# A change to a kernel

A Trainium2 kernel in Tile. Each change is traced through the code before it is run; then its result is given, and at the end why.

## The inputs

From the reference program:

~~~python
D_MODEL = 2048
BATCH = 1
SEQ = 512
DEPTH = 1
CHUNK = 64
N_META = 16
PAD_LEAD = CHUNK - N_META
EPS = 1e-6
SSD_HEADS = 32
SSD_HEAD_DIM = 64
D_SSD = SSD_HEADS * SSD_HEAD_DIM
SSD_GROUPS = 8
SSD_HEADS_PER_GROUP = SSD_HEADS // SSD_GROUPS
D_STATE = 128
CONV_WIDTH = 4
D_CONV = D_SSD + 2 * SSD_GROUPS * D_STATE
ATT_Q_HEADS = 16
ATT_KV_HEADS = 4
ATT_REP = ATT_Q_HEADS // ATT_KV_HEADS
ATT_HEAD_DIM = 64
D_ATT = ATT_Q_HEADS * ATT_HEAD_DIM
D_KV = ATT_KV_HEADS * ATT_HEAD_DIM
WINDOW = 128
WINDOW_CHUNKS = WINDOW // CHUNK
BAND = (WINDOW_CHUNKS + 1) * CHUNK
ROPE_THETA = 10000.0
D_MIX = D_SSD + D_ATT
D_IN_PROJ = D_SSD + D_CONV + SSD_HEADS + D_ATT + 2 * D_KV + D_ATT
kernel_name = "hymba_ssd_swa_sink_streaming_layer"
_drawn_inputs = setup_inputs
def setup_inputs(seed: int = 0) -> dict:
    key = jax.random.key(seed)
    ks = jax.random.split(key, 14)
    f32 = jnp.float32
    x = jax.random.normal(ks[0], (BATCH, SEQ, D_MODEL), f32)
    meta_tokens = jax.random.normal(ks[1], (N_META, D_MODEL), f32)
    norm_pre_w = 1.0 + 0.01 * jax.random.normal(ks[2], (DEPTH, D_MODEL), f32)
    w_in = jax.random.normal(ks[3], (DEPTH, D_MODEL, D_IN_PROJ), f32) * D_MODEL ** -0.5
    conv_w = jax.random.normal(ks[4], (DEPTH, CONV_WIDTH, D_CONV), f32) * CONV_WIDTH ** -0.5
    conv_b = 0.02 * jax.random.normal(ks[5], (DEPTH, D_CONV), f32)
    dt0 = jnp.exp(jax.random.uniform(ks[6], (DEPTH, SSD_HEADS), f32,
                                     minval=math.log(1e-3), maxval=math.log(1e-1)))
    dt_bias = dt0 + jnp.log(-jnp.expm1(-dt0))
    a_log = jnp.log(jax.random.uniform(ks[7], (DEPTH, SSD_HEADS), f32, minval=1.0, maxval=16.0))
    d_skip = 1.0 + 0.01 * jax.random.normal(ks[8], (DEPTH, SSD_HEADS), f32)
    ssd_norm_w = 1.0 + 0.01 * jax.random.normal(ks[9], (DEPTH, D_SSD), f32)
    attn_sinks = 0.5 * jax.random.normal(ks[10], (DEPTH, ATT_Q_HEADS), f32)
    w_out = jax.random.normal(ks[11], (DEPTH, D_MIX, D_MODEL), f32) * D_MIX ** -0.5
    norm_post_w = 1.0 + 0.01 * jax.random.normal(ks[12], (DEPTH, D_MODEL), f32)
    return {"x": x, "meta_tokens": meta_tokens, "norm_pre_w": norm_pre_w, "w_in": w_in,
            "conv_w": conv_w, "conv_b": conv_b, "dt_bias": dt_bias, "a_log": a_log,
            "d_skip": d_skip, "ssd_norm_w": ssd_norm_w, "attn_sinks": attn_sinks,
            "w_out": w_out, "norm_post_w": norm_post_w}
def setup_inputs(seed=0):
    import zlib
    import numpy as np
    out = dict(_drawn_inputs(seed))
    spreads = {}
    factors = {'norm_pre_w': 5.152,
     'd_skip': 64.0,
     'ssd_norm_w': 63.424,
     'attn_sinks': 8.0,
     'norm_post_w': 46.9,
     'conv_b': 8.0}
    for name, (base, spread) in spreads.items():
        noise = np.random.default_rng([zlib.crc32(name.encode()), seed]).standard_normal(out[name].shape)
        drawn = base * np.exp(spread * noise) if base else spread * noise
        out[name] = __import__('jax').numpy.asarray(drawn.astype(out[name].dtype))
    for name, factor in factors.items():
        out[name] = (out[name] * factor).astype(out[name].dtype)
    return out
~~~

## The kernel

This version passes the check below.

~~~python
from contextlib import ExitStack
import concourse.bass as bass
import concourse.tile as tile
from concourse import mybir
from concourse._compat import with_exitstack
F32 = mybir.dt.float32
F32R = mybir.dt.float32r
AF = mybir.ActivationFunctionType
ALU = mybir.AluOpType
AX = mybir.AxisListType
PSUM = bass.MemoryType.PSUM
DRAM = bass.MemoryType.DRAM
P = 128
D = 2048
NM = 16
S = 512
T = NM + S
NKT = D // P
NT = S // P
HB = NM + 256
NH = 32
EPS = 1e-6
N_TILES = 68
NKO = 24
NST = 2
KH = NKO // 2
X_ROW = 576
C_ID, C_UC, C_MID, C_MSK, C_UM = 0, 128, 256, 384, 512
C_COS, C_SIN = 528, 528 + T
C_TOT = 528 + 2 * T
P_CW, P_CB, P_NW, P_DS, P_SK, P_DTB, P_AL = 0, 128, 160, 176, 192, 200, 232
P_TOT = 264
PM_X, PM_W, PM_TOT = 128, 384, 640
GROUP = [[("x", 0), ("z", 0), ("x", 1), ("z", 1)]] * 7 + [[("x", 0), ("x", 1), ("z", 0), ("z", 1)]]
@with_exitstack
def hybrid_layer(ctx, tc, x, pre, npre, w_in, w_dt, par, w_out, npost, cst, out):
    nc = tc.nc
    def sb(name, bufs=1, **kw):
        return tc.tile_pool(name=name, bufs=bufs, **kw)
    cpool = ctx.enter_context(sb("consts"))
    wpool = ctx.enter_context(sb("weights"))
    mapool = ctx.enter_context(sb("mix_att"))
    pj = ctx.enter_context(tc.tile_pool(name="pj", bufs=4, space=PSUM))
    wk = ctx.enter_context(tc.tile_pool(name="wk", bufs=4, space=PSUM))
    dpool = ctx.enter_context(tc.tile_pool(name="dram", bufs=1, space=DRAM))
    gap = ctx.enter_context(sb("gap", side="right"))
    gap.tile([P, 72], F32, name="gap")
    xpool = tc.alloc_tile_pool(name="xT", bufs=1)
    vpool = tc.alloc_tile_pool(name="conv", bufs=1)
    def bank(pool, name):
        return pool.tile([P, 512], F32, tag="b", name=name)
    ident = cpool.tile([P, P], F32, name="ident")
    nc.sync.dma_start(ident, cst[:, C_ID:C_ID + P])
    kc = cpool.tile([P, C_COS - C_UC], F32, name="kc")
    pr = cpool.tile([P, P_TOT], F32, name="pr")
    cw = pr[:, P_CW:P_CW + P].rearrange("p (a b) -> p a b", b=4)
    cb = cpool.tile([P, 32], F32, name="cb")
    hw = cpool.tile([P, 16], F32, name="hw")
    epsc = cpool.tile([P, 1], F32, name="epsc")
    nc.vector.memset(epsc, EPS)
    clock = [0.0]
    tasks = []
    def wake():
        while True:
            due = [t for t in tasks if t[0] <= clock[0]]
            if not due:
                return
            t = min(due, key=lambda v: v[0])
            tasks.remove(t)
            step(t[1])
    def step(gen):
        try:
            d = next(gen)
            tasks.append((clock[0] + d, gen))
        except StopIteration:
            pass
    def spawn(gen, delay=0.0):
        tasks.append((clock[0] + delay, gen))
    def tick(us):
        clock[0] += us
        wake()
    def pe(us):
        clock[0] += us
    NCI = 2 * N_TILES
    NCH = NCI + 7 * KH
    wsum = dpool.tile([4, 2, KH // 2, P, 1024], F32, name="wsum")
    def w_block(rows, cols):
        return w_out[2 * cols:2 * cols + 2, rows * KH // 2:(rows + 1) * KH // 2]
    W_SRC = [w_block(0, 0), wsum[1], w_block(1, 0), wsum[0], wsum[2], w_block(1, 1), wsum[3]]
    staged, ready = {}, {}
    pools = {}
    nload, nsplit = [0], [0]
    def load(upto):
        while nload[0] < min(upto, NCH):
            n = nload[0]
            if n % 4 > 1 and "o" in pools:
                st = pools["o"].tile([P, 1024], F32, tag="st", bufs=2, name=f"st{n}")
            else:
                st = wpool.tile([P, 1024], F32, tag="st", bufs=NST, name=f"st{n}")
            if n < NCI:
                src = w_in[n // 2, :, 1024 * (n % 2):1024 * (n % 2 + 1)]
            else:
                m = (n - NCI) % KH
                src = W_SRC[(n - NCI) // KH][m % 2, m // 2]
            nc.sync.dma_start(st, src)
            staged[n] = st
            nload[0] += 1
    def split_w(upto):
        while nsplit[0] < min(upto, NCH):
            n = nsplit[0]
            st = staged.pop(n)
            hi = wpool.tile([P, 1024], F32R, tag="hi", bufs=3, name=f"hi{n}")
            lo = wpool.tile([P, 1024], F32R, tag="lo", bufs=3, name=f"lo{n}")
            nc.scalar.copy(hi, st)
            nc.vector.tensor_tensor(lo, st, hi.bitcast(F32), ALU.subtract)
            ready[n] = (hi, lo)
            nsplit[0] += 1
    def use(n):
        split_w(n + (2 if n == NCI else 3))
        load(n + 3 + (4 if "o" in pools else NST))
        return ready.pop(n)
    wi = [0]
    xhg, xlg = [], []
    xpool.tile([P, 112], F32, name="xgap")
    for q in range(4):
        for xs_, nm in ((xhg, "xh"), (xlg, "xl")):
            xs_.append(xpool.tile([P, 4, X_ROW], F32R, name=f"{nm}{q}")[:, :, 0:T])
    xh = [xhg[k // 4][:, k % 4, :] for k in range(NKT)]
    xl = [xlg[k // 4][:, k % 4, :] for k in range(NKT)]
    def k_step(pieces, wh, wl, k):
        terms = ((wh, xh), (wh, xl), (wl, xh))
        if wi[0] == N_TILES and k == NKT - 1:
            terms = (terms[0], terms[2], terms[1])
        for j, (wt, xt) in enumerate(terms):
            for ps, a, b in pieces:
                nc.tensor.matmul(ps, wt, xt[k][:, a:b], start=(k == 0 and j == 0), stop=(k == NKT - 1 and j == 2))
    def banks(i, full):
        if full == "tail":
            return [(bank(pj, f"pa{i}")[:, 0:HB - 12], 12, HB), (bank(pj, f"pb{i}")[:, 0:T - HB], HB, T)]
        if full:
            return [(bank(pj, f"pa{i}")[:, 0:HB], 0, HB), (bank(pj, f"pb{i}")[:, 0:T - HB], HB, T)]
        return [(bank(pj, f"pa{i}"), NM, T)]
    def project(full):
        i = wi[0]
        wi[0] += 1
        pieces = banks(i, full)
        for h in range(2):
            hi, lo = use(2 * i + h)
            for kk in range(8):
                k_step(pieces, hi[:, kk * P:(kk + 1) * P], lo[:, kk * P:(kk + 1) * P], 8 * h + kk)
                tick(0.675 if full else 0.648)
        return pieces
    dtT = vpool.tile([P, T], F32, tag="xs", bufs=2, name="dtT")[0:NH, :]
    ones = cpool.tile([P, P], F32R, name="ones")
    nc.vector.memset(ones.bitcast(F32), 1.0)
    HALVES = (slice(0, 1024), slice(1024, D))
    with sb("pro", side="right") as pp:
        nwr = pp.tile([1, D], F32, name="nwr")
        nc.scalar.dma_start(nwr, npre.unsqueeze(0))
        pm = pp.tile([P, PM_TOT], F32, name="pm0")
        nc.sync.dma_start(pm, pre)
        nw = pp.tile([P, D], F32, name="nw")
        wd = pp.tile([P, NKT * NH], F32, name="wd")
        wdh = pp.tile([P, NKT, 2 * NH], F32R, name="wdh")
        ss = [pp.tile([P, 2], F32, name=f"ss{j}") for j in range(NT + 1)]
        nc.scalar.activation(ss[4][:, 0:1], epsc, AF.Sqrt)
        xts = {}
        for j in range(1, NT + 1):
            xts[j] = pp.tile([P, D], F32, name=f"x{j}")
            for cs in HALVES:
                nc.sync.dma_start(xts[j][:, cs], x[(j - 1) * P:j * P, cs])
            if j == 2:
                nc.sync.dma_start(wd, w_dt)
                load(NST)
        nc.sync.dma_start(pr, par)
        nc.sync.dma_start(kc, cst[:, C_UC:C_COS])
        def stats(j):
            junk = pp.tile([P, 1024], F32, tag="jk", bufs=1, name=f"jk{j}")
            for h, cs in enumerate(HALVES):
                nc.scalar.activation(junk, xts[j][:, cs], AF.Square, accum_out=ss[j][:, h:h + 1])
                if h == 0:
                    nc.scalar.activation(ss[j][:, 0:1], ss[j][:, 0:1], AF.Identity, bias=epsc, scale=1.0 / D)
            nc.scalar.activation(ss[j][:, 1:2], ss[j][:, 1:2], AF.Sqrt, bias=ss[j][:, 0:1], scale=1.0 / D)
        def norm(j, hs=(0, 1)):
            if 0 in hs:
                nc.vector.reciprocal(ss[j][:, 1:2], ss[j][:, 1:2])
            for cs in [HALVES[h] for h in hs]:
                xt = xts[j][:, cs]
                nc.vector.scalar_tensor_tensor(xt, xt, ss[j][:, 1:2], nw[:, cs], ALU.mult, ALU.mult)
        turned = {}
        def turn(j, qs, pool=wk):
            for q in qs:
                tp = turned[j, q] = bank(pool, f"xt{j}_{q}").rearrange("p (k t) -> p k t", t=P)
                for kk in range(4):
                    k = 4 * q + kk
                    nc.tensor.transpose(tp[:, kk, :], xts[j][:, k * P:(k + 1) * P], ident)
        def turn_meta():
            tp = bank(pj, "xt0")
            for b in range(2):
                nc.tensor.transpose(tp[:, b * P:(b + 1) * P], pm[:, PM_X + b * P:PM_X + (b + 1) * P], ident)
            tv = tp[:, 0:2 * P].rearrange("p (b t s) -> p b t s", b=2, s=8)
            for q in range(4):
                for b in range(2):
                    turned[0, q, b] = tv[:, b, :, 2 * q:2 * q + 2].rearrange("p t s -> p s t")
        def evac(j, qs, hi):
            c0, c1 = (NM + (j - 1) * P, NM + j * P) if j else (0, NM)
            for q in qs:
                parts = [(turned[j, q], slice(0, 4))] if j else [(turned[0, q, b], slice(b, 4, 2)) for b in range(2)]
                for tv, ks in parts:
                    dh = xhg[q][:, ks, c0:c1]
                    if hi:
                        (nc.scalar.copy if j else nc.vector.tensor_copy)(dh, tv)
                    else:
                        nc.vector.tensor_tensor(xlg[q][:, ks, c0:c1], tv, dh.bitcast(F32), ALU.subtract)
        def dt_half(half):
            a, b = ((0, HB), (HB, T))[half]
            pd = bank(pj, f"pdt{half}")[0:2 * NH, 0:b - a]
            steps = [(1, k) for k in range(12)] + [(0, k) for k in range(4)] + [(1, k) for k in range(12, 15)]
            steps += [(0, k) for k in range(4, 16)] + [(1, 15)]
            for n, (h, k) in enumerate(steps):
                if h:
                    nc.tensor.matmul(pd, wdh[:, k, :], xh[k][:, a:b], start=(n == 0), stop=(n == 31))
                else:
                    nc.tensor.matmul(pd[0:NH], wdh[:, k, 0:NH], xl[k][:, a:b], start=False, stop=False)
            return pd
        def dt_sum(half, pd):
            a, b = ((0, HB), (HB, T))[half]
            nc.scalar.copy(dtT[:, a:b], pd[NH:2 * NH])
            nc.vector.tensor_tensor(dtT[:, a:b], dtT[:, a:b], pd[0:NH], ALU.add)
        def k_half(half, ks):
            for k in ks:
                hi, lo = kt0[k // 8]
                kk = k % 8
                k_step(pieces0[half:half + 1], hi[:, kk * P:(kk + 1) * P], lo[:, kk * P:(kk + 1) * P], k)
        def warm(pool, n):
            wp = bank(pool, "warm")
            for _ in range(n):
                nc.tensor.matmul(wp[:, 0:P], ident, ident, start=True, stop=True)
        def high(n):
            hi = wpool.tile([P, 1024], F32R, tag="hi", bufs=3, name=f"hi{n}")
            nc.scalar.copy(hi, staged[n])
            return hi
        def low(n, hi):
            lo = wpool.tile([P, 1024], F32R, tag="lo", bufs=3, name=f"lo{n}")
            nc.vector.tensor_tensor(lo, staged.pop(n), hi.bitcast(F32), ALU.subtract)
            nsplit[0] = n + 1
            ready[n] = (hi, lo)
        def weights_row(c):
            wb = bank(wk, f"nw{c}")
            cs = slice(c * 512, (c + 1) * 512)
            nc.tensor.matmul(wb, ones[0:1, :].bitcast(F32), nwr[:, cs], start=True, stop=True)
            nc.vector.tensor_copy(nw[:, cs], wb)
        ET = mybir.EngineType
        with tc.manual_schedule(engines={ET.PE, ET.Activation, ET.DVE, ET.Pool}):
            weights_row(0)
            junk = pp.tile([P, 1024], F32, tag="jk", bufs=1, name="jk0")
            nc.scalar.activation(junk[:, 0:256], pm[:, PM_X:PM_X + 256], AF.Square, accum_out=ss[0][:, 0:1])
            weights_row(1)
            sp = bank(pj, "ms0")
            nc.tensor.matmul(sp[:, 0:1], pm[:, 0:P], ss[0][:, 0:1], start=True, stop=True)
            nc.scalar.activation(ss[0][:, 1:2], sp[:, 0:1], AF.Sqrt, bias=epsc, scale=1.0 / D)
            weights_row(2)
            nc.vector.reciprocal(ss[0][:, 1:2], ss[0][:, 1:2])
            x0 = pm[:, PM_X:PM_X + 256]
            nc.vector.scalar_tensor_tensor(x0, x0, ss[0][:, 1:2], pm[:, PM_W:PM_W + 256], ALU.mult, ALU.mult)
            stats(1)
            norm(1, (0,))
            weights_row(3)
            turn_meta()
            norm(1, (1,))
            evac(0, range(4), True)
            stats(2)
            turn(1, (0, 1))
            warm(pj, 2)
            turn(1, (2, 3))
            evac(1, range(4), True)
            wdv = wd.rearrange("p (k c) -> p k c", c=NH)
            nc.scalar.copy(wdh[:, :, 0:NH], wdv)
            norm(2)
            warm(pj, 6)
            turn(2, (0, 1, 2), pj)
            evac(0, range(4), False)
            evac(1, range(4), False)
            turn(2, (3,))
            evac(2, range(4), True)
            nc.vector.tensor_tensor(wdh[:, :, NH:2 * NH], wdv, wdh[:, :, 0:NH].bitcast(F32), ALU.subtract)
            warm(wk, 8)
            evac(2, range(4), False)
            h0 = high(0)
            low(0, h0)
            stats(3)
            norm(3)
            h1 = high(1)
            stats(4)
            low(1, h1)
            load(2 + NST)
            norm(4)
            pd0 = dt_half(0)
            pieces0 = banks(0, True)
            kt0 = [ready.pop(0), ready.pop(1)]
            k_half(0, range(6))
            turn(3, range(4))
            evac(3, range(4), True)
            k_half(0, range(6, 12))
            evac(3, range(4), False)
            turn(4, (0, 1))
            k_half(0, range(12, 16))
            turn(4, (2, 3))
            evac(4, range(4), True)
            evac(4, range(4), False)
            dt_sum(0, pd0)
            nc.vector.tensor_scalar(pr[:, P_CW:P_CW + P], pr[:, P_CW:P_CW + P], 0.5, None, ALU.mult)
            nc.vector.tensor_scalar(cb, pr[:, P_CB:P_CB + 32], 0.5, None, ALU.mult)
            nc.vector.tensor_scalar(hw, pr[:, P_NW:P_NW + 16], 0.5, None, ALU.mult)
            split_w(3)
            load(3 + NST)
            k_half(1, range(16))
            dt_sum(1, dt_half(1))
        wi[0] = 1
    NJ = NT + 1
    W5 = NJ * NH
    dt = cpool.tile([P, NJ, NH], F32, name="dt")
    dtm = cpool.tile([NM, NH], F32, name="dtm")
    acs = cpool.tile([P, NT * NH], F32, name="acs")
    dte = cpool.tile([P, NT, NH], F32, name="dte")
    cdec = cpool.tile([P, NT * NH], F32, name="cdec")
    scr = dpool.tile([2, NH, NT, P], F32, name="scr")
    mix = [None] * NKO
    ap = tc.alloc_tile_pool(name="att", bufs=1, side="right", reuse_waits="tile")
    rt = ap.tile([P, 2 * T], F32, name="rt")
    nc.sync.dma_start(rt, cst[:, C_COS:C_TOT])
    cos, sin = rt[:, 0:T], rt[:, T:2 * T]
    def steps():
        sp = ap
        tp = bank(wk, "dtp")
        for j in range(NT):
            nc.tensor.transpose(tp[:, j * NH:(j + 1) * NH], dtT[:, NM + j * P:NM + (j + 1) * P], ident[0:NH, 0:NH])
        nc.tensor.transpose(tp[0:NM, NT * NH:W5], dtT[:, 0:NM], ident[0:NH, 0:NH])
        pe(0.3)
        xr = sp.tile([P, NJ, NH], F32, name="xr")
        nc.vector.memset(xr, 0.0)
        bias = pr[:, P_DTB:P_DTB + NH]
        nc.vector.tensor_tensor(xr[:, 0:NT, :], tp[:, 0:NT * NH].rearrange("p (j h) -> p j h", h=NH),
                                bias.unsqueeze(1).to_broadcast([P, NT, NH]), ALU.add)
        nc.vector.tensor_tensor(xr[0:NM, NT, :], tp[0:NM, NT * NH:W5], bias[0:NM], ALU.add)
        u = sp.tile([P, NJ, NH], F32, name="u")
        w = sp.tile([P, NJ, NH], F32, tag="w", bufs=1, name="w")
        lw = sp.tile([P, NJ, NH], F32, name="lw")
        ea = sp.tile([P, NH], F32, name="ea")
        nc.vector.scalar_tensor_tensor(u, xr, -1.0, xr, ALU.mult, ALU.min)
        nc.scalar.activation(u, u, AF.Exp)
        nc.scalar.activation(ea, pr[:, P_AL:P_AL + NH], AF.Exp)
        nc.vector.tensor_scalar(w, u, 1.0, None, ALU.add)
        nc.scalar.activation(lw, w, AF.Ln)
        nc.vector.scalar_tensor_tensor(u, w, -1.0, u, ALU.add, ALU.subtract)
        nc.vector.reciprocal(w, w)
        nc.vector.tensor_tensor(u, u, w, ALU.mult)
        nc.vector.tensor_tensor(lw, lw, u, ALU.subtract)
        nc.vector.scalar_tensor_tensor(dt, xr, 0.0, lw, ALU.max, ALU.add)
        da = sp.tile([P, NJ, NH], F32, tag="w", bufs=1, name="da")
        nc.vector.scalar_tensor_tensor(da, dt, -1.0, ea.unsqueeze(1).to_broadcast([P, NJ, NH]), ALU.mult, ALU.mult)
        yield 14.0
        daf = da.rearrange("p j h -> p (j h)")
        cm = bank(wk, "cm")
        nc.tensor.matmul(cm[:, 0:P], kc[:, C_UC - P:C_UC - P + P], daf[:, 0:P], start=True, stop=True)
        nc.tensor.matmul(cm[:, P:2 * P], kc[:, C_MID - P:C_MID - P + P], daf[:, 0:P], start=True, stop=True)
        nc.tensor.matmul(cm[:, 2 * P:3 * P], ones.bitcast(F32), daf[:, 0:P], start=True, stop=True)
        nc.tensor.matmul(cm[0:NM, 3 * P:3 * P + NH], kc[0:NM, C_UM - P:C_UM - P + NM], daf[0:NM, P:W5], start=True, stop=True)
        pe(0.9)
        nc.vector.tensor_copy(acs, cm[:, 0:P])
        mid = sp.tile([P, P], F32, name="mid")
        nc.scalar.copy(mid, cm[:, P:2 * P])
        nc.scalar.activation(cdec, cm[:, 2 * P:3 * P], AF.Exp)
        en = sp.tile([P, P], F32, tag="en", bufs=1, name="en")
        nc.vector.tensor_tensor(en, cm[:, 2 * P:3 * P], mid, ALU.subtract)
        nc.vector.tensor_tensor(en, en, acs, ALU.subtract)
        nc.scalar.activation(dte.rearrange("p j h -> p (j h)"), en, AF.Exp)
        nc.scalar.activation(dtm, cm[0:NM, 3 * P:3 * P + NH], AF.Exp)
        nc.vector.tensor_tensor(dtm, dtm, dt[0:NM, NT, :], ALU.mult)
        ec = sp.tile([P, P], F32, tag="en", bufs=1, name="ec")
        nc.vector.tensor_tensor(ec, acs, mid, ALU.add)
        nc.scalar.activation(ec, ec, AF.Exp)
        yield 8.0
        tr = bank(wk, "tr")
        nc.tensor.transpose(tr[:, 0:P], acs, ident)
        nc.tensor.transpose(tr[:, P:2 * P], ec, ident)
        pe(0.25)
        rows = sp.tile([P, 2, P], F32, name="rows")
        nc.vector.tensor_copy(rows.rearrange("p a l -> p (a l)"), tr[:, 0:2 * P])
        yield 3.0
        for j in range(NT):
            nc.sync.dma_start(scr[:, :, j, :].rearrange("a h l -> h a l"), rows[j * NH:(j + 1) * NH])
    kh = ap.tile([P, 4, T], F32R, name="kh")
    kl = ap.tile([P, 4, T], F32R, name="kl")
    vt = ap.tile([P, NT, 256], F32, name="vt")
    vm = ap.tile([NM, 256], F32, name="vm")
    pbuf = ap.tile([P, 8, 256], F32, name="pbuf")
    pbv = pbuf.rearrange("p (j c) k -> p j c k", c=2)
    nc.vector.memset(pbv[:, 0, 0, 80:144], 0.0)
    nc.vector.memset(pbv[:, 1:4, 0, 192:256], 0.0)
    nc.vector.memset(pbv[:, 1:4, 1, 0:64], 0.0)
    def rope(pieces, dst, name):
        base = pieces[0][1]
        for ps, a, b in pieces:
            n = b - a
            sw = ap.tile([P, 512], F32, tag="sw", bufs=1, name=f"sw{name}{a}")
            for r0, r1 in ((0, 32), (32, 0), (64, 96), (96, 64)):
                nc.scalar.copy(sw[r0:r0 + 32, 0:n], ps[r1:r1 + 32, :])
            d = dst[:, a - base:b - base]
            nc.vector.tensor_tensor(d, ps, cos[:, a:b], ALU.mult)
            nc.vector.tensor_tensor(sw[:, 0:n], sw[:, 0:n], sin[:, a:b], ALU.mult)
            nc.vector.tensor_tensor(d, d, sw[:, 0:n], ALU.add)
    def keys(t, pieces):
        kr = ap.tile([P, T], F32, tag="kr", bufs=1, name=f"kr{t}")
        rope(pieces, kr, f"k{t}")
        for hh in range(2):
            src = kr[64 * hh:64 * hh + 64, :]
            g = 2 * t + hh
            own = kh[64 * hh:64 * hh + 64, g, :]
            for half in (hh, 1 - hh):
                rows = slice(64 * half, 64 * half + 64)
                nc.scalar.activation(kh[rows, g, :], src, AF.Copy, scale=0.125)
            for half in range(2):
                rows = slice(64 * half, 64 * half + 64)
                nc.vector.scalar_tensor_tensor(kl[rows, g, :], src, 0.125, own.bitcast(F32),
                                               ALU.mult, ALU.subtract)
    def values(t, pieces):
        vv = ap.tile([P, T], F32, tag="kr", bufs=1, name=f"vv{t}")
        for ps, a, b in pieces:
            nc.scalar.copy(vv[:, a:b], ps)
        yield 6.0
        tp = bank(wk, f"vtp{t}")
        for j in range(NT):
            nc.tensor.transpose(tp[:, j * P:(j + 1) * P], vv[:, NM + j * P:NM + (j + 1) * P], ident)
        tq = bank(wk, f"vtq{t}")
        nc.tensor.transpose(tq[0:NM, 0:P], vv[:, 0:NM], ident)
        pe(0.5)
        nc.vector.tensor_copy(vt[:, :, t * P:(t + 1) * P], tp.rearrange("p (j c) -> p j c", c=P))
        nc.vector.tensor_copy(vm[:, t * P:(t + 1) * P], tq[0:NM, 0:P])
    def weight_sums():
        w11, w12, w21, w22 = [w_block(r, c) for r in range(2) for c in range(2)]
        moves = [((0, w12, None), (2, w22, None)), ((0, w11, ALU.add), (2, w12, ALU.add)),
                 ((1, wsum[2], None),), ((1, w11, ALU.add),), ((3, wsum[1], None),), ((3, w21, ALU.add),)]
        for c in range(0, KH // 2, 2):
            for mv in moves:
                for d, src, op in mv:
                    for b in range(2):
                        kw = {} if op is None else {"accum_op": op}
                        nc.gpsimd.dma_start(wsum[d, b, c:c + 2], src[b, c:c + 2], max_dma_last_dim=4096, **kw)
                yield 14.0
    spawn(weight_sums(), 6.0)
    keys(0, pieces0)
    spawn(steps(), 3.0)
    keys(1, project(True))
    spawn(values(0, project(True)))
    wake()
    spawn(values(1, project(True)))
    wake()
    gates = {}
    def attend(hp, pieces):
        kv = hp // 2
        qr = ap.tile([P, S], F32, tag="qr", bufs=1, name=f"qr{hp}")
        rope(pieces, qr, f"q{hp}")
        qs = ap.tile([P, 8, 2, 64], F32R, tag="qs", bufs=1, name=f"qs{hp}")
        for hh in range(2):
            own = slice(64 * hh, 64 * hh + 64)
            oth = slice(64 - 64 * hh, 128 - 64 * hh)
            qv = qr[own, :].rearrange("p (c t) -> p c t", t=64)
            nc.scalar.copy(qs[own, :, hh, :], qv)
            nc.vector.tensor_tensor(qs[oth, :, hh, :], qv, qs[own, :, hh, :].bitcast(F32), ALU.subtract)
        yield 10.0
        sink = pr[:, P_SK + hp:P_SK + hp + 1]
        mx = ap.tile([P, 8], F32, tag="mx", bufs=2, name=f"mx{hp}")
        ng = ap.tile([P, 8], F32, tag="ng", bufs=2, name=f"ng{hp}")
        sm = ap.tile([P, 8], F32, tag="sm", bufs=2, name=f"sm{hp}")
        es = ap.tile([P, 8], F32, tag="es", bufs=2, name=f"es{hp}")
        def span(i):
            if i < 2:
                return 0, (80, 144)[i], 0
            o = 64 * (i % 2)
            return o, o + 192, NM + (i // 2 - 1) * P + o
        for j in range(NT):
            sv = bank(wk, f"sc{hp}_{j}").rearrange("p (c k) -> p c k", c=2)
            for c in range(2):
                o0, o1, t0 = span(2 * j + c)
                lq = qs[:, 2 * j + c].rearrange("p h t -> p (h t)")
                nc.tensor.matmul(sv[:, c, o0:o1], lq, kh[:, kv, t0:t0 + o1 - o0], start=True, stop=False)
                nc.tensor.matmul(sv[:, c, o0:o1], lq, kl[:, kv, t0:t0 + o1 - o0], start=False, stop=True)
            pe(0.43)
            for i in (2 * j, 2 * j + 1):
                o0, o1, _ = span(i)
                nc.vector.tensor_reduce(mx[:, i:i + 1], sv[:, i % 2, o0:o1], AX.X, ALU.max)
            nc.vector.tensor_scalar(ng[:, 2 * j:2 * j + 2], mx[:, 2 * j:2 * j + 2], sink, -1.0, ALU.max, ALU.mult)
            for i in (2 * j, 2 * j + 1):
                o0, o1, _ = span(i)
                nc.scalar.activation(pbuf[:, i, o0:o1], sv[:, i % 2, o0:o1], AF.Exp, bias=ng[:, i:i + 1],
                                     accum_out=sm[:, i:i + 1])
        nc.scalar.activation(es, ng, AF.Exp, bias=sink)
        nc.vector.tensor_tensor(sm, sm, es, ALU.add)
        nc.vector.reciprocal(sm, sm)
        for i in range(8):
            o0, o1, _ = span(i)
            nc.vector.tensor_scalar(pbuf[:, i, o0:o1], pbuf[:, i, o0:o1], sm[:, i:i + 1], None, ALU.mult)
        yield 9.0
        pts = []
        tm = bank(wk, f"ptm{hp}")
        for sl in range(2):
            nc.tensor.transpose(tm[0:NM, sl * P:(sl + 1) * P], pbuf[:, sl, 0:16], ident)
        pm = ap.tile([NM, 2, 2, 64], F32, tag="pm", bufs=1, name=f"pm{hp}")
        nc.vector.tensor_copy(pm.rearrange("p a b c -> p (a b c)"), tm[0:NM, 0:2 * P])
        for kt in range(NT):
            nsl = 4 if kt < NT - 1 else 2
            tp = bank(wk, f"ptp{hp}_{kt}")
            for sl in range(nsl):
                i = 2 * kt + sl
                src = pbuf[:, i, 16:144] if i < 2 else (pbuf[:, i, 128:256] if sl < 2 else pbuf[:, i, 0:128])
                nc.tensor.transpose(tp[:, sl * P:(sl + 1) * P], src, ident)
            pe(0.11 * nsl)
            pt = ap.tile([P, 4, 2, 64], F32, tag="pt", bufs=4, name=f"pt{hp}_{kt}")
            nc.scalar.copy(pt.rearrange("p a b c -> p (a b c)")[:, 0:nsl * P], tp[:, 0:nsl * P])
            pts.append(pt)
            if kt % 2:
                yield 1.5
        yield 2.0
        av = bank(wk, f"av{hp}")
        for j in range(NT):
            terms = []
            for h in range(2):
                cs = slice(kv * 64, kv * 64 + 64)
                prev = (vm[:, cs], pm[:, :, h, :]) if j == 0 else (vt[:, j - 1, cs], pts[j - 1][:, 2:4, h, :])
                terms.append((prev, (vt[:, j, cs], pts[j][:, 0:2, h, :])))
            for s_ in range(2):
                for h in range(2):
                    lt, rh = terms[h][s_]
                    nc.tensor.matmul(av[h * 64:h * 64 + 64, j * P:(j + 1) * P], lt, rh,
                                     start=(s_ == 0), stop=(s_ == 1))
        pe(2.2)
        while hp not in gates:
            yield 1.0
        if hp % 2 == 0:
            mix[hp // 2] = mapool.tile([P, 2, S], F32, tag="m", bufs=4, name=f"ma{hp}")
        m = mix[hp // 2][:, hp % 2]
        nc.vector.scalar_tensor_tensor(m, av, 0.5, gates[hp], ALU.mult, ALU.mult)
    for hp in range(8):
        spawn(attend(hp, project(False)))
        wake()
        gp = project(False)[0][0]
        gs = ap.tile([P, S], F32, tag="gs", bufs=2, name=f"gs{hp}")
        th = ap.tile([P, S], F32, tag="gt", bufs=1, name=f"gt{hp}")
        nc.scalar.activation(th, gp, AF.Tanh, scale=0.5)
        nc.vector.scalar_tensor_tensor(gs, th, 1.0, gp, ALU.add, ALU.mult)
        gates[hp] = gs
    ub = [vpool.tile([P, T + 3], F32, name=f"ub{i}") for i in range(2)]
    for t in ub:
        nc.vector.memset(t[:, 0:3], 0.0)
    nconv = [0]
    def conv(pieces, ct, tag, bufs, c0=0):
        uu = ub[nconv[0] % 2]
        nconv[0] += 1
        for ps, a, b in pieces:
            nc.scalar.copy(uu[:, 3 + a:3 + b], ps)
        dst = vpool.tile([P, T], F32, tag=tag, bufs=bufs, name=f"cv{ct}")
        th = vpool.tile([P, T], F32, tag="th", bufs=1, name=f"ct{ct}")
        d, n = dst[:, c0:T], T - c0
        nc.vector.tensor_scalar(d, uu[:, 3 + c0:3 + T], cw[:, ct, 3:4], cb[:, ct:ct + 1], ALU.mult, ALU.add)
        for tap in (2, 1, 0):
            nc.vector.scalar_tensor_tensor(d, uu[:, tap + c0:tap + T], cw[:, ct, tap:tap + 1], d, ALU.mult, ALU.add)
        nc.scalar.activation(th[:, 0:n], d, AF.Tanh)
        nc.vector.scalar_tensor_tensor(d, th[:, 0:n], 1.0, d, ALU.add, ALU.mult)
        return dst
    acsv = acs.rearrange("p (j h) -> p j h", h=NH)
    cdv = cdec.rearrange("p (j h) -> p j h", h=NH)
    def open_pools():
        ap.release()
        pools["y"] = tc.alloc_tile_pool(name="mix_y", bufs=1, side="right", reuse_waits="tile")
        pools["s"] = tc.alloc_tile_pool(name="ssd", bufs=1, side="right", reuse_waits="tile")
    grp = {}
    def cb_task(g, bT, cT):
        spool = pools["s"]
        cbp = bank(wk, f"cbp{g}")
        btp = bank(wk, f"btp{g}")
        bmp = bank(wk, f"bmp{g}")
        for j in range(NT):
            cs = slice(NM + j * P, NM + (j + 1) * P)
            nc.tensor.matmul(cbp[:, j * P:(j + 1) * P], bT[:, cs], cT[:, cs], start=True, stop=True)
        for j in range(NT):
            cs = slice(NM + j * P, NM + (j + 1) * P)
            nc.tensor.transpose(btp[:, j * P:(j + 1) * P], bT[:, cs], ident)
        nc.tensor.transpose(bmp[0:NM, 0:P], bT[:, 0:NM], ident)
        pe(1.4)
        cbm = spool.tile([P, NT, P], F32, tag="cbm", bufs=1, name=f"cbm{g}")
        nc.vector.tensor_tensor(cbm, cbp.rearrange("p (j l) -> p j l", l=P),
                                kc[:, C_MSK - P:C_MSK - P + P].unsqueeze(1).to_broadcast([P, NT, P]), ALU.mult)
        bt = spool.tile([P, NT, P], F32, tag="bt", bufs=1, name=f"bt{g}")
        nc.scalar.copy(bt.rearrange("p j n -> p (j n)"), btp)
        bm = spool.tile([NM, P], F32, tag="bm", bufs=1, name=f"bm{g}")
        nc.vector.tensor_copy(bm, bmp[0:NM, 0:P])
        grp[g] = (cbm, bt, bm)
        return
        yield
    rows_of, gate_of, unit = {}, {}, {}
    def row_load(u_):
        rows_of[u_] = []
        for h in range(2):
            R = pools["s"].tile([P, NT, P], F32, tag="R", bufs=4, name=f"R{u_}_{h}")
            nc.gpsimd.dma_start(R, scr[0, 2 * u_ + h].partition_broadcast(P))
            rows_of[u_].append(R)
    def row_task(u_):
        h0 = 2 * u_
        rr = rows_of[u_]
        yield 5.0
        for h in range(2):
            R = rr[h]
            for j in range(NT):
                nc.vector.tensor_scalar(R[:, j, :], R[:, j, :], acsv[:, j, h0 + h:h0 + h + 1], 0.0,
                                        ALU.subtract, ALU.min)
            nc.scalar.activation(R, R, AF.Exp)
    def unit_task(u_, xs, cT):
        spool = pools["s"]
        g, ct = divmod(u_, 2)
        h0 = 2 * u_
        mm = rows_of.pop(u_)
        if u_ < 15:
            row_load(u_ + 1)
        yield 2.5
        cbm, bt, bm = grp[g]
        for h in range(2):
            nc.vector.tensor_tensor(mm[h], mm[h], cbm, ALU.mult)
        yield 9.0
        xp = bank(wk, f"xp{u_}")
        for j in range(NT):
            nc.tensor.transpose(xp[:, j * P:(j + 1) * P], xs[:, NM + j * P:NM + (j + 1) * P], ident)
        xm = bank(wk, f"xm{u_}")
        nc.tensor.transpose(xm[0:NM, 0:P], xs[:, 0:NM], ident)
        pe(0.55)
        xmd = spool.tile([NM, 2, 64], F32, tag="xmd", bufs=1, name=f"xmd{u_}")
        nc.vector.tensor_tensor(xmd, xm[0:NM, 0:P].rearrange("p (h c) -> p h c", c=64),
                                dtm[:, h0:h0 + 2].unsqueeze(2).to_broadcast([NM, 2, 64]), ALU.mult)
        xd = spool.tile([P, NT, 2, 64], F32, tag="xd", bufs=1, name=f"xd{u_}")
        nc.vector.tensor_tensor(xd, xp.rearrange("p (j h c) -> p j h c", h=2, c=64),
                                dt[:, 0:NT, h0:h0 + 2].unsqueeze(3).to_broadcast([P, NT, 2, 64]), ALU.mult)
        xe = spool.tile([P, NT - 1, 2, 64], F32, tag="xe", bufs=1, name=f"xe{u_}")
        nc.gpsimd.tensor_tensor(xe, xd[:, 0:NT - 1],
                                dte[:, 0:NT - 1, h0:h0 + 2].unsqueeze(3).to_broadcast([P, NT - 1, 2, 64]), ALU.mult)
        ev = spool.tile([P, NT, P], F32, tag="ev", bufs=2, name=f"ev{u_}")
        for h in range(2):
            nc.gpsimd.dma_start(ev[64 * h:64 * h + 64], scr[1, h0 + h].partition_broadcast(64))
        yield 3.0
        yd = bank(wk, f"yd{u_}")
        for j in range(NT):
            for h in range(2):
                nc.tensor.matmul(yd[64 * h:64 * h + 64, j * P:(j + 1) * P], xd[:, j, h, :], mm[h][:, j, :],
                                 start=True, stop=True)
        pe(1.1)
        yy = spool.tile([P, S], F32, tag="yy", bufs=2, name=f"yy{u_}")
        nc.vector.scalar_tensor_tensor(yy, xs[:, NM:T], pr[:, P_DS + u_:P_DS + u_ + 1], yd, ALU.mult, ALU.add)
        yield 1.5
        stp = bank(wk, f"stp{u_}")
        nc.tensor.matmul(stp[:, 0:P], bm, xmd.rearrange("p h c -> p (h c)"), start=True, stop=True)
        for j in range(NT - 1):
            nc.tensor.matmul(stp[:, (j + 1) * P:(j + 2) * P], bt[:, j, :],
                             xe[:, j].rearrange("p h c -> p (h c)"), start=True, stop=True)
        pe(0.9)
        st = spool.tile([P, NT, 2, 64], F32, tag="sta", bufs=1, name=f"sta{u_}")
        spv = stp.rearrange("p (j h c) -> p j h c", h=2, c=64)
        nc.vector.tensor_copy(st[:, 0], spv[:, 0])
        for j in range(NT - 1):
            for h in range(2):
                nc.vector.scalar_tensor_tensor(st[:, j + 1, h, :], st[:, j, h, :], cdv[:, j, h0 + h:h0 + h + 1],
                                               spv[:, j + 1, h, :], ALU.mult, ALU.add)
        yield 8.0
        yo = bank(wk, f"yo{u_}")
        for j in range(NT):
            nc.tensor.matmul(yo[:, j * P:(j + 1) * P], st[:, j].rearrange("p h c -> p (h c)"),
                             cT[:, NM + j * P:NM + (j + 1) * P], start=True, stop=True)
        pe(0.9)
        evf = ev.rearrange("p j l -> p (j l)")
        nc.vector.tensor_tensor(evf, yo, evf, ALU.mult)
        nc.vector.tensor_tensor(yy, yy, evf, ALU.add)
        while u_ not in gate_of:
            yield 0.7
        nc.vector.tensor_tensor(yy, yy, gate_of.pop(u_), ALU.mult)
        sq = spool.tile([P, S], F32, tag="sq", bufs=2, name=f"sq{u_}")
        nc.scalar.activation(sq, yy, AF.Square, scale=0.5)
        unit[u_] = (yy, sq)
        if ct == 0:
            return
        y0, sq0 = unit.pop(u_ - 1)
        nc.vector.tensor_tensor(sq, sq0, sq, ALU.add)
        sh = spool.tile([P, S], F32R, tag="sq", bufs=2, name=f"sh{g}")
        sl = spool.tile([P, S], F32R, tag="zs", bufs=1, name=f"sl{g}")
        nc.scalar.copy(sh, sq)
        nc.vector.tensor_tensor(sl, sq, sh.bitcast(F32), ALU.subtract)
        yield 9.5
        msp = bank(wk, f"ms{g}")
        nc.tensor.matmul(msp, ones, sh, start=True, stop=False)
        nc.tensor.matmul(msp, ones, sl, start=False, stop=True)
        pe(0.45)
        sq = spool.tile([P, S], F32, tag="sq", bufs=2, name=f"rs{g}")
        nc.scalar.activation(sq, msp, AF.Sqrt, bias=epsc, scale=1.0 / 256)
        nc.vector.reciprocal(sq, sq)
        mix[4 + g] = pools["y"].tile([P, 2, S], F32, tag="m", bufs=8, name=f"my{g}")
        for v, yt in ((u_ - 1, y0), (u_, yy)):
            nc.vector.scalar_tensor_tensor(mix[4 + g][:, v % 2], yt, hw[:, v:v + 1], sq, ALU.mult, ALU.mult)
    for g in range(8):
        cT = conv(project("tail"), 24 + g, "cT", 2, NM)
        if g == 0:
            while any(True for _ in tasks):
                clock[0] = min(t[0] for t in tasks)
                wake()
            open_pools()
            row_load(0)
        bT = conv(project(True), 16 + g, "bT", 1)
        spawn(cb_task(g, bT, cT), 11.0)
        for kind, ct in GROUP[g]:
            u_ = 2 * g + ct
            if kind == "x":
                spawn(row_task(u_), 3.0)
                xs = conv(project(True), u_, "xs", 2)
                spawn(unit_task(u_, xs, cT), 0.0)
                wake()
                continue
            zp = project(False)[0][0]
            if u_ == 15:
                th = pools["s"].tile([P, S], F32, tag="sq", bufs=2, name=f"zt{u_}")
            else:
                th = vpool.tile([P, T], F32, tag="th", bufs=1, name=f"zt{u_}")
            nc.scalar.activation(th[:, 0:S], zp, AF.Tanh, scale=0.5)
            zs = pools["s"].tile([P, S], F32, tag="zs", bufs=1, name=f"zs{u_}")
            nc.vector.scalar_tensor_tensor(zs, th[:, 0:S], 1.0, zp, ALU.add, ALU.mult)
            gate_of[u_] = zs
    assert wi[0] == N_TILES
    vpool.release()
    xpool.release()
    pools["o"] = o1 = ctx.enter_context(sb("o1", reuse_waits="tile"))
    LO, HI = slice(0, 256), slice(256, 512)
    NP = KH // 2
    s1, s2 = [None] * NP, [None] * NP
    def sums(i):
        h1, h2 = mix[i], mix[NP + i]
        s1[i] = o1.tile([P, 2, 256], F32, name=f"s1_{i}")
        s2[i] = o1.tile([P, 2, 256], F32, name=f"s2_{i}")
        nc.vector.tensor_tensor(s1[i], h2[:, :, HI], h1[:, :, HI], ALU.subtract)
        nc.vector.tensor_tensor(s2[i], s1[i], h1[:, :, LO], ALU.add)
    def held(p, i):
        h1, h2 = mix[i], mix[NP + i]
        if p == 1:
            sums(i)
        elif p == 4:
            nc.vector.tensor_tensor(h1[:, :, HI], h1[:, :, LO], h1[:, :, HI], ALU.subtract)
        elif p == 5:
            nc.vector.tensor_tensor(s2[i], s2[i], h2[:, :, LO], ALU.subtract)
        src = (h1[:, :, LO], s2[i], h2[:, :, LO], s1[i], h1[:, :, HI], s2[i], h2[:, :, HI])[p]
        ah = o1.tile([P, 2, 256], F32R, tag="ah", bufs=9, name=f"ah{p}_{i}")
        al = o1.tile([P, 2, 256], F32R, tag="al", bufs=9, name=f"al{p}_{i}")
        nc.scalar.copy(ah, src)
        nc.vector.tensor_tensor(al, src, ah.bitcast(F32), ALU.subtract)
        return ah, al
    ops = {}
    with tc.high_priority(offset=400):
        ops[0] = held(0, 0)
    npw = o1.tile([P, D], F32, name="npw")
    nc.sync.dma_start(npw, npost.partition_broadcast(P))
    ssq = o1.tile([P, NT, 4], F32, name="ssq")
    uu, vv, oo, xr, rs = {}, {}, {}, {}, {}
    def o_tile(name):
        return pools["c"].tile([P, S], F32, name=name)
    def weigh(t, b, src):
        n = b if t < 2 else (0, 3, 1, 2)[b]
        jk = o1.tile([P, S], F32, tag="jk", bufs=1, name=f"jk{t}_{b}")
        nc.scalar.activation(jk, src, AF.Square, accum_out=ssq[:, t, n:n + 1])
        nc.vector.tensor_tensor(oo[t, b], src, npw[:, b * 512:(b + 1) * 512], ALU.mult)
    def residual(t):
        pool, nb = (mapool, 4) if t < 2 else (pools["y"], 8)
        for h in range(2):
            xq = pool.tile([P, 2, S], F32, tag="m", bufs=nb, name=f"xr{t}_{h}")
            nc.sync.dma_start(xq.rearrange("p a b -> p (a b)"), x[t * P:(t + 1) * P, h * 1024:(h + 1) * 1024])
            xr[t, 2 * h], xr[t, 2 * h + 1] = xq[:, 0], xq[:, 1]
    def finish(t, last):
        nc.scalar.activation(rs[t][:, 1:2], ssq[:, t, 3:4], AF.Sqrt, bias=rs[t][:, 0:1], scale=1.0 / D)
        nc.vector.reciprocal(rs[t][:, 1:2], rs[t][:, 1:2])
        for b in [b for b in range(4) if b != last] + [last]:
            nc.vector.scalar_tensor_tensor(oo[t, b], oo[t, b], rs[t][:, 1:2], xr[t, b], ALU.mult, ALU.add)
            nc.sync.dma_start(out[t * P:(t + 1) * P, b * 512:(b + 1) * 512], oo[t, b])
    def presum(t):
        rs[t] = o1.tile([P, 2], F32, tag="ors", bufs=4, name=f"ors{t}")
        nc.vector.tensor_reduce(rs[t][:, 0:1], ssq[:, t, 0:3], AX.X, ALU.add)
        nc.vector.tensor_scalar(rs[t][:, 0:1], rs[t][:, 0:1], 1.0 / D, EPS, ALU.mult, ALU.add)
    def done(p, t, b, ps):
        if p == 0:
            if "c" not in pools:
                assert not tasks
                pools["s"].release()
                pools["c"] = tc.alloc_tile_pool(name="o2", bufs=1, side="right", reuse_waits="tile")
            oo[t, b] = o_tile(f"c11_{t}_{b}")
            nc.scalar.copy(oo[t, b], ps)
        elif p == 1:
            uu[t, b] = o_tile(f"u{t}_{b}")
            nc.vector.tensor_tensor(uu[t, b], ps, oo[t, b], ALU.subtract)
        elif p == 2:
            c = oo[t, b]
            nc.vector.tensor_tensor(c, ps, c, ALU.add)
            weigh(t, b, c)
        elif p == 3:
            vv[t, b] = o_tile(f"v{t}_{b}")
            nc.vector.tensor_tensor(vv[t, b], uu[t, b], ps, ALU.subtract)
        elif p == 4:
            c = oo[t + 2, b + 2] = o_tile(f"c22_{t}_{b}")
            nc.vector.tensor_tensor(c, vv[t, b], ps, ALU.subtract)
            nc.vector.tensor_tensor(uu[t, b], ps, uu[t, b], ALU.subtract)
            weigh(t + 2, b + 2, c)
        elif p == 5:
            if b == 1:
                presum(t)
            c = oo[t, b + 2] = vv[t, b]
            nc.vector.tensor_tensor(c, c, ps, ALU.subtract)
            weigh(t, b + 2, c)
            if b == 1:
                finish(t, 3)
        else:
            if b == 1:
                presum(t + 2)
            c = oo[t + 2, b] = uu[t, b]
            nc.vector.tensor_tensor(c, ps, c, ALU.add)
            weigh(t + 2, b, c)
            if b == 1:
                finish(t + 2, 1)
    tb = [(t, b) for t in range(2) for b in range(2)]
    for p in range(7):
        pss = {v: bank((pj, wk)[p % 2], f"po{p}_{v[0]}{v[1]}") for v in tb}
        last = 3 if p == 6 else 1
        order = [(i, t) for i in range(KH - last) for t in range(2)]
        order += [(i, t) for t in range(2) for i in range(KH - last, KH)]
        wts = {}
        for i, t in order:
            if i not in wts:
                wts[i] = use(NCI + p * KH + i)
                if i % 2 == 0:
                    n = p * NP + i // 2
                    for m in range(n + 1, min(n + 3, 7 * NP)):
                        if m not in ops:
                            ops[m] = held(m // NP, m % NP)
                if p == 5 and i in (0, 2):
                    residual(i // 2)
                if p == 6 and i in (2, 4):
                    residual(1 + i // 2)
            hi, lo = wts[i]
            ah, al = ops[p * NP + i // 2]
            b = i % 2
            cs = slice(t * P, (t + 1) * P)
            for kk in range(2):
                ws = slice(kk * 512, (kk + 1) * 512)
                for j, (a, w_) in enumerate(((ah, hi), (ah, lo), (al, hi))):
                    nc.tensor.matmul(pss[t, b], a[:, kk, cs], w_[:, ws], start=(i < 2 and kk == 0 and j == 0),
                                     stop=(i >= KH - 2 and kk == 1 and j == 2))
                tick(0.68)
            if i >= KH - 2:
                done(p, t, b, pss[t, b])
    pools["c"].release()
    pools["y"].release()
def _constants():
    import numpy as np
    c = np.zeros((P, C_TOT), np.float32)
    i = np.arange(P)
    c[:, C_ID:C_ID + P] = np.eye(P)
    before = (i < 64).astype(np.float32)
    c[:, C_UC:C_UC + P] = (i[:, None] <= i[None, :]).astype(np.float32) - before[:, None]
    c[:, C_MID:C_MID + P] = before[:, None]
    c[:, C_MSK:C_MSK + P] = i[:, None] <= i[None, :]
    c[:NM, C_UM:C_UM + NM] = i[:NM, None] > i[None, :NM]
    inv = (10000.0 ** (-np.arange(32, dtype=np.float64) / 32)).astype(np.float32)
    ang = (np.arange(T, dtype=np.float32)[None, :] * inv[:, None]).astype(np.float64)
    sgn = np.where((i // 32) % 2 == 0, -1.0, 1.0)
    c[:, C_COS:C_COS + T] = np.cos(ang)[i % 32]
    c[:, C_SIN:C_SIN + T] = np.sin(ang)[i % 32] * sgn[:, None]
    return c
def kernel(**inputs):
    import numpy as np
    import concourse.bacc as bacc
    from concourse.bass_utils import run_bass_kernel_spmd
    a = {k: np.asarray(v) for k, v in inputs.items()}
    w = a["w_in"][0]
    cols = [np.arange(7200 + 128 * t, 7328 + 128 * t) for t in range(4)]
    for hp in range(8):
        cols.append(np.arange(6176 + 128 * hp, 6304 + 128 * hp))
        cols.append(np.arange(7712 + 128 * hp, 7840 + 128 * hp))
    for g in range(8):
        cols.append(np.arange(2048 + 3072 + 128 * g, 2048 + 3072 + 128 * (g + 1)))
        cols.append(np.arange(2048 + 2048 + 128 * g, 2048 + 2048 + 128 * (g + 1)))
        for kind, ct in GROUP[g]:
            u = 2 * g + ct + 16 * (kind == "x")
            cols.append(np.arange(128 * u, 128 * (u + 1)))
    wv = w.reshape(NKT, P, -1)
    w_in = np.stack([wv[:, :, c[0]:c[-1] + 1].transpose(1, 0, 2).reshape(P, NKT * P) for c in cols])
    w_dt = wv[:, :, 6144:6176].transpose(1, 0, 2).reshape(P, NKT * NH)
    order = list(range(16, 24)) + list(range(16))
    w_out = a["w_out"][0].reshape(NKO, P, 4, 512)[order].reshape(NKO // 2, 2, P, 4, 512)
    w_out = w_out.transpose(3, 0, 2, 1, 4).reshape(4, NKO // 2, P, 1024)
    par = np.concatenate([
        a["conv_w"][0].reshape(4, 32, P).transpose(2, 1, 0).reshape(P, P),
        a["conv_b"][0].reshape(32, P).T,
        a["ssd_norm_w"][0].reshape(16, P).T,
        np.repeat(a["d_skip"][0], 64).reshape(16, P).T,
        np.repeat(a["attn_sinks"][0], 64).reshape(8, P).T,
        np.broadcast_to(a["dt_bias"][0], (P, NH)),
        np.broadcast_to(a["a_log"][0], (P, NH)),
    ], axis=1)
    i = np.arange(P) // 8
    pre = np.concatenate([(i[:, None] == i[None, :]).astype(np.float32), a["meta_tokens"].reshape(P, 256),
                          np.tile(a["norm_pre_w"][0].reshape(8, 256), (16, 1))], axis=1)
    arrs = {"x": a["x"][0], "pre": pre, "npre": a["norm_pre_w"][0], "w_in": w_in, "w_dt": w_dt,
            "par": par, "w_out": w_out, "npost": a["norm_post_w"][0], "cst": _constants()}
    nc = bacc.Bacc("TRN2", target_bir_lowering=False, num_devices=1)
    arrays, args = {}, []
    for name, v in arrs.items():
        v = np.ascontiguousarray(v)
        arrays[f"in_{name}"] = v
        args.append(nc.dram_tensor(f"in_{name}", v.shape, mybir.dt.from_np(v.dtype), kind="ExternalInput").ap())
    args.append(nc.dram_tensor("out_0", (S, D), F32, kind="ExternalOutput").ap())
    with tile.TileContext(nc) as tc:
        hybrid_layer(tc, *args)
    r = run_bass_kernel_spmd(nc, [arrays], core_ids=[0])
    return r.results[0]["out_0"].reshape(1, S, D)
~~~

## The check

Each version is built for the chip and then run in the instruction-level simulator with its race detector on. The run must end, and the outputs must be finite and agree with the reference within bounds. A version can fail by a data race, a semaphore race, a deadlock, NaN or inf, wrong values, a read of memory that it has not written, or a refusal by the build. The simulator fills memory that was never written with NaN and refuses most reads of bytes that still belong to an earlier tile. Tile gives a tile its slot at its first write; tiles of one tag take their slots in the order in which the code first writes them, while other ready work may be reordered; a deadlock over slots is found when the kernel is built. The race detector takes semaphore waits and drains, with what follows from them, as order. Queue order serves between TensorE's matmuls and transposes, except in the row-tile case below; on another engine it does not order a compute instruction's write after an earlier compute instruction's read, whatever the distance. It also counts as data races, when nothing orders them, two engines on one PSUM bank and 32-partition quadrant, reads included; two matmuls from different row tiles of one tiling mode into one bank and quadrant; and two Pool instructions in which different Q7 cores both read or both write the same 16 partitions, the cores being counted from each operand's start partition. A wait on an engine's compute instruction covers its earlier compute instructions. Most reads of SBUF or PSUM bytes last written under another tensor's name are refused, padding included.

## Change 1, to the kernel above

~~~diff
--- before.py
+++ after.py
@@ -438,16 +438,21 @@
         nc.vector.tensor_copy(vt[:, :, t * P:(t + 1) * P], tp.rearrange("p (j c) -> p j c", c=P))
         nc.vector.tensor_copy(vm[:, t * P:(t + 1) * P], tq[0:NM, 0:P])
     def weight_sums():
-        w11, w12, w21, w22 = [w_block(r, c) for r in range(2) for c in range(2)]
-        moves = [((0, w12, None), (2, w22, None)), ((0, w11, ALU.add), (2, w12, ALU.add)),
-                 ((1, wsum[2], None),), ((1, w11, ALU.add),), ((3, wsum[1], None),), ((3, w21, ALU.add),)]
-        for c in range(0, KH // 2, 2):
-            for mv in moves:
-                for d, src, op in mv:
-                    for b in range(2):
-                        kw = {} if op is None else {"accum_op": op}
-                        nc.gpsimd.dma_start(wsum[d, b, c:c + 2], src[b, c:c + 2], max_dma_last_dim=4096, **kw)
-                yield 14.0
+        w11, w12, w21, w22 = [w_block(r, q) for r in range(2) for q in range(2)]
+        for n in range(2 * KH):
+            at = (n // 2 % 2, n // 4, slice(None), slice(512 * (n % 2), 512 * (n % 2) + 512))
+            ta, tb_, tc_, td, te = [vpool.tile([P, T], F32, tag=tag, bufs=bufs, name=f"ws{n}_{m}")[:, 0:512]
+                                    for m, (tag, bufs) in enumerate((("cT", 2), ("cT", 2), ("bT", 1), ("xs", 2), ("xs", 2)))]
+            for to, fr in ((ta, w11), (tb_, w12), (td, w22), (tc_, w21)):
+                nc.gpsimd.dma_start(to, fr[at])
+            yield 5.0
+            nc.vector.tensor_tensor(te, ta, tb_, ALU.add)
+            nc.vector.tensor_tensor(td, td, tb_, ALU.add)
+            nc.vector.tensor_tensor(tb_, td, ta, ALU.add)
+            nc.vector.tensor_tensor(tc_, tc_, tb_, ALU.add)
+            for m, fr in enumerate((te, tb_, td, tc_)):
+                nc.gpsimd.dma_start(wsum[m][at], fr)
+            yield 6.3
     spawn(weight_sums(), 6.0)
     keys(0, pieces0)
     spawn(steps(), 3.0)
~~~

### Trace

1. The diff has one hunk, in `weight_sums`.
- `w_block(r, c)` becomes `w_block(r, q)`, only a new loop name.
- The accumulate DMAs in DRAM are replaced by 24 trips. Each loads four [128, 512] fp32 pieces from `w_out` on the Pool queue into `vpool` tiles: `ta`, `tb_` (tag `cT`, 2 slots), `tc_` (tag `bT`, 1 slot) and `td` (tag `xs`, 2 slots); `te`, also tag `xs`, is first written by an add.
- Four VectorE adds follow after `yield 5.0`, then four Pool DMAs into `wsum[m][at]`, then `yield 6.3`.
- No PSUM bank is touched, and no semaphore is written by hand.

2. Indices. `at = (n // 2 % 2, n // 4, slice(None), slice(512 * (n % 2), ...))`. n=0 gives (0, 0, all, 0:512), n=13 gives (0, 3, all, 512:1024), n=23 gives (1, 5, all, 512:1024). `w_block` yields [2, 6, 128, 1024] and `wsum[m]` the same shape. The 24 trips cover 2·6·2 pieces once each, so coverage is complete and in bounds.

3. Arithmetic. Before: sum 0 = w12+w11, sum 2 = w22+w12, sum 1 = sum 2 + w11, sum 3 = sum 1 + w21. Now: `te` = w11+w12, `td` = w22+w12, `tb_` = td+w11, `tc_` = w21+tb_. `enumerate((te, tb_, td, tc_))` stores these to 0, 1, 2, 3. `te` reads `tb_` before it is overwritten. The values match up to rounding.

4. Legality and bytes. Every add has fp32 SBUF operands on VectorE; each DMA is fp32 to fp32 between DRAM and SBUF. The Trainium skill's DMA page allows plain DMAs from the Pool queue. Each tile is written over 0:512 before that range is read. The tags already exist with [P, T] tiles and the same bufs, so there is no growth in space.

5. Does `te` of trip 0 collide with `dtT`, which is also tag `xs`? `dtT` is the first `xs` tile, `td` of trip 0 the second, `te` the third. `te` needs the slot of `dtT`, whose last readers are the transposes at the head of `steps()`. These are spawned with 3.0, while `weight_sums` starts at 6.0 and writes `te` at about 11. The readers precede `te` in the code and need nothing from it. The slot comes free.

6. Trip 0 to trip 1 in steady state. `ta` is last read by the third add, `tb_` by the fourth add and its store, `tc_` and `td` by their stores. Nothing in trip 0 awaits trip 1, so each tag turns over.

7. Do the trips finish before `conv` takes the same tags? The clock is worked out from the ticks. It is 0 at the spawn, since the prologue never calls `tick`. Three `project(True)` give 3·16·0.675 = 32.4. Sixteen `project(False)` give 16·16·0.648 = 165.9. `project("tail")` of g=0 adds 10.8. Sum 209.1.

8. The `pe` charges come on top. `steps` 0.3+0.9+0.25 = 1.45; `values` 2·0.5 = 1.0. `attend` costs 4·0.43 + 0.11·14 + 2.2 = 5.46 each, at most 8·5.46 = 43.7. The clock at the first `conv` is therefore at most 209.1+1.45+1.0+43.7 = 255.2.

9. The trips need at least 5.0+6.3 = 11.3 each, rounded up to the next wake. Starting no earlier than 6.0, trip n begins no earlier than 6+11.3n. Trip 22 begins no earlier than 254.6 and trip 23 no earlier than 265.9. Rounding 5.0 to 8 ticks (5.18) and 6.3 to 10 ticks (6.48) gives nearer 11.66, so trip 22 is near 262. `attend(7)` also cannot finish in time: its yields of 10, 9, 1.5, 1.5 and 2 exceed the two projections left. The clock is then nearer 253. Trip 23 follows the conv even under the loosest bounds, and trip 22 very probably too.

10. What happens to the late trips? In g=0, `cT = conv(project("tail"), 24 + g, "cT", 2, NM)` creates `cv24` first. Then `while any(True for _ in tasks)` runs every remaining task, `weight_sums` included, before `bT = conv(project(True), 16 + g, "bT", 1)`. The code order of first writes in tag `cT` is thus ..., `cv24`, `ws23_0`, `ws23_1` (and trip 22 alike); in tag `bT` it is ..., `ws23_2`, `cv16`.

11. Slots for such a late trip. `cv24` holds one `cT` slot and `ta` the other. `tb_` needs one of them back.
- Release of `ta` needs `nc.vector.tensor_tensor(te, ta, tb_, ALU.add)`, which reads `tb_` itself.
- Release of `cv24` needs its readers: the `cbp` matmuls in `cb_task(0)` and the `yo` matmuls of units 0 and 1.

12. Can the readers of `cv24` go ahead by reordering? The `cbp` matmul takes `bT[:, cs]`, which is `cv16`. Tag `bT` has one slot and `tc_` comes before `cv16` in it. `tc_` is released only after `tensor_tensor(tc_, tc_, tb_, ALU.add)` and its store, and that add needs `tb_`. The cycle is `tb_` → `cv24` released → `cv16` written → `tc_` released → `tb_`. Every edge is data or slot order, so reordering other ready work cannot break it.

13. Could `cv24` be freed some other way? Its slot must last through the later reads in `cb_task` and `unit_task(0)`, `unit_task(1)`, all emitted after the drain loop. None precedes trip 23.

14. Other places: `wsum` is read by `load` only from chunk `NCI` on, long after in the code, through the same DRAM tile. No ordering fault appears there.

15. Weighing. The sums, indices and operands are right, and early trips turn their slots over. The late trips are traced after `cv24` and before `cv16`, where two `cT` slots cannot hold `cv24`, `ta` and `tb_` at once. This closes a circular wait that holds on every schedule and would be met when slots are assigned at build. The forecast is a deadlock.

Verdict before the run: it deadlocks (chance of passing: 4 in 100).

### Result

The version deadlocked.

~~~text
DeadlockException: Deadlock detected!
Tile ws21_2_3455 (needed by I-3461, InstDMACopy from kernel.py::447) is waiting for a slot of tag 'bT' of pool 'conv' (bufs=1); all of that tag's slots are held by ws20_2_3438.
Tile xr0_0_10938 (needed by I-10939, InstDMACopy from kernel.py::782) is waiting for a slot of tag 'm' of pool 'mix_att' (bufs=4); all of that tag's slots are held by ma0_1467, ma2_2015, ma4_2572, ma6_3129.
Tile ws20_1_3437 (needed by I-3442, InstDMACopy from kernel.py::447) is waiting for a slot of tag 'cT' of pool 'conv' (bufs=2); all of that tag's slots are held by cv24_3410, ws20_0_3436.
Tile R2_0_4024 (needed by I-4025, InstDMACopy from kernel.py::611) is waiting for a slot of tag 'R' of pool 'ssd' (bufs=4); all of that tag's slots are held by R0_0_3511, R0_1_3513, R1_0_3765, R1_1_3767.
Tile ev2_4661 (needed by I-4662, InstDMACopy from kernel.py::652) is waiting for a slot of tag 'ev' of pool 'ssd' (bufs=2); all of that tag's slots are held by ev0_3863, ev1_4132.
Tile pa26_4105 (needed by I-4113, InstMatmult from kernel.py::136) is waiting for a slot of tag 'b' of pool 'pj' (bufs=4); all of that tag's slots are held by pa23_3769, pa24_3870, pa25_4028, pb24_3871.
Tile hi55_4188 (needed by I-4190, InstTensorCopy from kernel.py::114) is waiting for a slot of tag 'hi' of pool 'weights' (bufs=3); all of that tag's slots are held by hi52_4029, hi53_4071, hi54_4107.
Tile st57_4192 (needed by I-4193, InstDMACopy from kernel.py::105) is waiting for a slot of tag 'st' of pool 'weights' (bufs=2); all of that tag's slots are held by st55_4075, st56_4111.
If the tiles on a line above must be live at the same time, raise bufs= for their tag or give some of them another tag.
  line 925, in kernel: with tile.TileContext(nc) as tc:
~~~

## Trying a fix

Steps 10 to 12 found this cycle. The message shows it earlier, at trip 20: `ws20_1` waits on tag `cT`, held by `cv24` and `ws20_0`; `ws21_2` waits on `bT`, held by `ws20_2`. The trips must drain before `cv24` is first written.

~~~diff
--- before.py
+++ after.py
@@ -709,5 +709,5 @@
             nc.vector.scalar_tensor_tensor(mix[4 + g][:, v % 2], yt, hw[:, v:v + 1], sq, ALU.mult, ALU.mult)
     for g in range(8):
-        cT = conv(project("tail"), 24 + g, "cT", 2, NM)
+        tail = project("tail")
         if g == 0:
             while any(True for _ in tasks):
@@ -716,4 +716,5 @@
             open_pools()
             row_load(0)
+        cT = conv(tail, 24 + g, "cT", 2, NM)
         bT = conv(project(True), 16 + g, "bT", 1)
         spawn(cb_task(g, bT, cT), 11.0)
~~~

All 24 trips now precede `cv24` in tag `cT`, as they already precede `cv16` and the first `xs` conv tile, and each trip frees its own slots. The drain holds `pa20` and `pb20` a little longer, but its tasks take banks from `wk`, and `conv` emits no matmul. No space is added. A second fault hidden behind the build error remains possible; none is visible in the sums or the DRAM ordering. Chance of passing: 90 in 100.

The patched version passed the check.

The pass confirms that all 24 trips can share the conv tags once `cv24` comes after the drain. The patch cures the fault and keeps the whole change, though it was not run on a chip. It gives up the first conv's place ahead of the late trips. The cause's "must drain before `cv24` is first written" is too strong: separate tags for the five tiles, given the space, would also break the circle.

## Why change 1 failed

The rule comes from the check's text: tiles of one tag are first written in code order, so a late tile cannot overtake an earlier one whose release depends on it. In the original kernel the sums used no `vpool` tile, so the drain loop could run late trips between the two convs without touching their slots.

On a chip. The build stops while the instructions are being ordered, so no program exists and nothing reaches a chip.

The trace in hindsight. The verdict before the run was right. Steps 10 to 12 decided it, and they hold.

Step 9 is false in its estimate, "gives nearer 11.66, so trip 22 is near 262". At that pace trip 20 would start near 239 and trip 21 near 251, before its own figure of 253 for the conv. The message shows four trips late, 20 to 23. By that same 253 the average period was above about 12.3. The lower bound of 265.9 for trip 23 holds, and alone it carries the verdict.

The patched version shows that the order of `cv24` and the drain is enough to decide the case, with the yields left as they are.

To carry over. When a clock-paced background task borrows tiles from tags that the main code also uses, compute whether its last trip starts before the main code's next tile of those tags. If a drain loop runs the rest later, trace who holds each slot at that point.
